# A change to a kernel

A Trainium2 kernel in Tile for eight cores. Each change is traced through the code before it is run; then its result is given, and at the end why.

## The inputs

From the reference program:

~~~python
D_MODEL = 1024
BATCH = 1
SEQ = 512
DEPTH = 2
GRID_W = 64
CTX_LEN = 256
N_MIXERS = 2
EXPAND = 2
D_BRANCH = EXPAND * D_MODEL
FNET_GROUPS = 8
FNET_GROUP_DIM = D_BRANCH // FNET_GROUPS
RET_QK_DIM = 256
RET_HEADS = D_MODEL // RET_QK_DIM
RET_V_DIM = D_BRANCH // RET_HEADS
RET_CHUNK = 128
RET_IN_DIM = 2 * RET_HEADS * RET_QK_DIM + 2 * D_BRANCH
ROPE_BASE = 10000.0
EPS = 1e-6
N_FNET_LAYERS = (DEPTH + 1) // 2
N_RET_LAYERS = DEPTH // 2
kernel_name = 'hybrid_fnet_retention_dit_trunk'
_drawn_inputs = setup_float32
def setup_float32(seed: int = 0) -> dict:
    key = jax.random.key(0)
    ks = jax.random.split(key, 16)
    f32 = jnp.float32
    nrm = lambda k, s: jax.random.normal(k, s, f32)
    return {
        'x': nrm(ks[0], (BATCH, SEQ, D_MODEL)),
        'c': nrm(ks[1], (BATCH, D_MODEL)),
        'ctx': nrm(ks[2], (BATCH, CTX_LEN, D_MODEL)),
        'c_ctx': nrm(ks[3], (D_MODEL,)),
        'norm_g': 1.0 + 0.02 * nrm(ks[4], (DEPTH, D_MODEL)),
        'ada_w': nrm(ks[5], (DEPTH, D_MODEL, 3 * D_MODEL)) * (0.5 * D_MODEL ** -0.5),
        'ada_b': 0.01 * nrm(ks[6], (DEPTH, 3 * D_MODEL)),
        'fnet_w_in': nrm(ks[7], (N_FNET_LAYERS, D_MODEL, 2 * D_BRANCH)) * D_MODEL ** -0.5,
        'fnet_w_out': nrm(ks[8], (N_FNET_LAYERS, D_BRANCH, D_MODEL)) * D_BRANCH ** -0.5,
        'ret_w_in': nrm(ks[9], (N_RET_LAYERS, D_MODEL, RET_IN_DIM)) * D_MODEL ** -0.5,
        'ret_w_out': nrm(ks[10], (N_RET_LAYERS, D_BRANCH, D_MODEL)) * D_BRANCH ** -0.5,
        'ret_decay': (-5.0 - jnp.arange(RET_HEADS, dtype=f32))[None, None, :]
                     + 0.1 * nrm(ks[11], (N_RET_LAYERS, 2, RET_HEADS)),
        'final_g': 1.0 + 0.02 * nrm(ks[12], (D_MODEL,)),
    }
def setup_float32(seed=0):
    import zlib
    import numpy as np
    out = dict(_drawn_inputs(seed))
    spreads = {}
    factors = {'norm_g': 6.865, 'ada_b': 4.977, 'final_g': 2.888}
    for name, (base, spread) in spreads.items():
        noise = np.random.default_rng([zlib.crc32(name.encode()), seed]).standard_normal(out[name].shape)
        drawn = base * np.exp(spread * noise) if base else spread * noise
        out[name] = __import__('jax').numpy.asarray(drawn.astype(out[name].dtype))
    for name, factor in factors.items():
        out[name] = (out[name] * factor).astype(out[name].dtype)
    return out
def setup_inputs():
    return {k: jnp.asarray(v).astype(jnp.bfloat16) for k, v in setup_float32(0).items()}
~~~

## The kernel

This version passes the check below.

~~~python
import numpy as np
import ml_dtypes
from concourse import mybir, bass
BF = mybir.dt.bfloat16
F32 = mybir.dt.float32
AF = mybir.ActivationFunctionType
OP = mybir.AluOpType
AX = mybir.AxisListType
G8 = [list(range(8))]
EPS = 1e-6
L, LC, D = 512, 256, 1024
ALL = ("core_a", "core_b", "hbm")
def input_shard_spec():
    return {
        "x": (None, None, ALL),
        "ctx": (None, None, ALL),
        "c": (None, ALL),
        "c_ctx": (ALL,),
        "ada_w": (None, ALL, None),
        "fnet_w_out": (None, ALL, None),
        "ret_decay": (None, None, ("core_a", "core_b")),
    }
def _rdft(n):
    l = np.arange(n)[:, None].astype(np.float64)
    kc = np.arange(n // 2 + 1)[None, :]
    ks = np.arange(1, n // 2)[None, :]
    return np.concatenate([np.cos(2 * np.pi * l * kc / n), np.sin(2 * np.pi * l * ks / n)], axis=1) / np.sqrt(n)
def _bf(a):
    return np.ascontiguousarray(a).astype(ml_dtypes.bfloat16)
def _consts():
    p = np.arange(128)
    fl = _rdft(L).reshape(4, 128, L).transpose(1, 0, 2)
    fc = _rdft(LC).reshape(2, 128, LC).transpose(1, 0, 2)
    ch = np.arange(256)[:, None].astype(np.float64)
    d = np.arange(256)[None, :]
    cd = np.concatenate([np.cos(2 * np.pi * ch * d / 256), np.sin(2 * np.pi * ch * d / 256)], axis=1) / 16.0
    cd = cd.reshape(2, 128, 512).transpose(1, 0, 2)
    ident = np.eye(128)
    rot = np.zeros((128, 128))
    rot[p[:64] + 64, p[:64]] = -1.0
    rot[p[:64], p[:64] + 64] = 1.0
    quad = (p[:, None] % 32 == p[None, :] % 32).astype(np.float64)
    small = np.concatenate([ident, rot, quad], axis=1)
    f = 10000.0 ** (-(p % 64) / 64.0)
    pos = np.arange(512)
    rope = np.zeros((8, 128, 2, 512))
    for c in range(8):
        ang = (pos // 64 if c % 2 == 0 else pos % 64)[None, :] * f[:, None]
        rope[c, :, 0], rope[c, :, 1] = np.cos(ang), np.sin(ang)
    return _bf(fl), _bf(fc), _bf(cd), _bf(small), _bf(rope)
def kernel(tc, ins, outs):
    nc = tc.nc
    fl_c, fc_c, cd_c, small_c, rope_c = _consts()
    fl_d = nc.inline_tensor(fl_c, name="k_fl")
    fc_d = nc.inline_tensor(fc_c, name="k_fc")
    cd_d = nc.inline_tensor(cd_c, name="k_cd")
    small_d = nc.inline_tensor(small_c, name="k_small")
    rope_d = nc.inline_tensor(rope_c, name="k_rope")
    out = outs[0]
    V, S, PE, G = nc.vector, nc.scalar, nc.tensor, nc.gpsimd
    ld = nc.sync.dma_start
    ET = mybir.EngineType
    order_all = {ET.PE, ET.Activation, ET.DVE, ET.Pool, ET.SP}
    with tc.sbuf_pool(name="sb", bufs=1) as sb, tc.psum_pool(name="ps", bufs=8) as pp, tc.manual_schedule(engines=order_all):
        cnt = [0]
        pairs = (("hl", "qk_all0"), ("adaw0", "Pm"), ("adaw1", "qk_all1"), ("wu0", "h1h0"), ("wz0", "h1h1"), ("fl", "h1c"),
                 ("hc", "kc_all"), ("wo0", "h1p0"), ("osrcc", "osrcb"), ("odst2", "o_all0"), ("odst0", "o_all1"),
                 ("odst1", "h1p1"), ("wi", "t1"), ("Dc2", "qkp"), ("un", "v"), ("xo", "fsrc0"), ("xn", "fsrc1"))
        share = {n: a for a, b in pairs for n in (a, b)}
        def T(shape, dt=BF, name=None):
            cnt[0] += 1
            name = name or f"t{cnt[0]}"
            return sb.tile(shape, dt, name=name, tag=share.get(name, name))
        def PS():
            return pp.tile([128, 512], F32, name="ps", tag="ps")
        def mm(o, lhsT, rhs, start, stop, **kw):
            PE.matmul(o, lhsT=lhsT, rhs=rhs, start=start, stop=stop, **kw)
        def bcast(items):
            with tc.collective(replica_groups=G8, shared_outs=[i[0] for i in items], sems=len(items)) as cc:
                ns = [cc.remote_dma_broadcast_einops(dst, src, remote_sem=sem, **{kind: pat})
                      for sem, (dst, src, kind, pat) in zip(cc.sems, items)]
                for sem, n, it in zip(cc.sems, ns, items):
                    cc.wait_inc(sem, n, acquire=[it[0]])
        AG = ("repeat", "R p f -> S p R f")
        A2A = ("rearrange", "R p S f -> S p R f")
        LNEXP = "natural_log_exp_and_others"
        def evac(eng, out_ap, ps_ap, scale=None, bias=None):
            if eng == "s":
                if scale is None:
                    S.copy(out_ap, ps_ap)
                elif bias is None:
                    S.mul(out_ap, ps_ap, scale)
                else:
                    S.activation(out_ap, ps_ap, AF.Identity, bias=bias, scale=scale)
            else:
                if scale is None:
                    V.tensor_copy(out_ap, ps_ap)
                elif bias is None:
                    V.tensor_scalar_mul(out_ap, ps_ap, scale)
                else:
                    V.tensor_scalar(out_ap, ps_ap, scale, bias, OP.mult, OP.add)
        def warm(n):
            ps = PS()
            for _ in range(n):
                mm(ps[:], ones[:], wsrc[:], True, True)
        def rsqrt(dst, src, scale, shape, nm):
            t = T([128, *shape], F32, "ln" + nm)
            S.activation(t[:], src, AF.Ln, scale=scale, bias=epst[:])
            S.activation(dst, t[:], AF.Exp, scale=-0.5)
        craw = T([128, 2], BF, "craw")
        xo = T([128, 6, 128], BF, "xo")
        adaw = [T([128, 3072], BF, f"adaw{i}") for i in range(2)]
        dec = T([128, 2], BF, "dec")
        ld(out=xo[:, 0:4], in_=ins["x"][0].rearrange("(p t) c -> p t c", t=4))
        ld(out=xo[:, 4:6], in_=ins["ctx"][0].rearrange("(p t) c -> p t c", t=2))
        S.dma_start(out=craw[:, 0:1], in_=ins["c"][0, :].rearrange("(p o) -> p o", o=1))
        ld(out=adaw[0][:], in_=ins["ada_w"][0])
        S.dma_start(out=craw[:, 1:2], in_=ins["c_ctx"][:].rearrange("(p o) -> p o", o=1))
        S.dma_start(out=dec[:], in_=ins["ret_decay"][0, :, :].rearrange("d o -> o d").to_broadcast([128, 2]))
        S.preload_act_table_set("silu_and_others")
        small = T([128, 384], BF, "small")
        ident, rot, quad = small[:, 0:128], small[:, 128:256], small[:, 256:384]
        brow = T([64, 128], BF, "brow")
        ones = T([128, 128], BF, "ones")
        epst = T([128, 1], F32, "epst")
        V.memset(ones[:], 1.0)
        wsrc = T([128, 512], BF, "wsrc")
        V.memset(wsrc[:], 0.0)
        V.memset(epst[:], EPS)
        wi = T([128, 896], mybir.dt.int32, "wi")
        G.iota(wi[:], pattern=[[1, 896]], base=-384, channel_multiplier=-1)
        pid = nc.sync.partition_id()
        pidv = V.partition_id()
        wu0 = T([128, 8, 256], BF, "wu0")
        wz0 = T([128, 8, 256], BF, "wz0")
        fl = T([128, 4, L], BF, "fl")
        fc = T([128, 2, LC], BF, "fc")
        cd = T([128, 2, 512], BF, "cd")
        wo0 = T([128, 2, D], BF, "wo0")
        wf = ins["fnet_w_in"]
        sil = T([128, 2], BF, "sil")
        S.activation(sil[:], craw[:], AF.Silu)
        S.preload_act_table_set(LNEXP)
        ssq = T([128, 6], F32, "ssq")
        ssa = T([128, 8, 6], F32, "ssa")
        junk = T([128, 128], BF, "junk")
        for t in range(6):
            V.scalar_tensor_tensor(junk[:], xo[:, t], 1.0, xo[:, t], OP.mult, OP.mult, accum_out=ssq[:, t : t + 1])
        V.memset(small[0:1, 0:2], 0.0)
        ld(out=small[:], in_=small_d[:, :])
        ld(out=wu0[:], in_=wf[0, :, bass.ds(pid * 256, 256)].rearrange("(k p) c -> p k c", p=128))
        ld(out=brow[0:48, :], in_=ins["ada_b"].rearrange("i (b p) -> (i b) p", p=128))
        ld(out=brow[48:64, :], in_=ins["norm_g"].rearrange("i (b p) -> (i b) p", p=128))
        bcast([(ssa[:], ssq[:], *AG)])
        W = T([128, 896], F32, "W")
        V.tensor_copy(W[:], wi[:])
        def ada_partial(i):
            ps = PS()
            for b in range(24):
                mm(ps[:, 2 * b : 2 * b + 2], adaw[i][:, 128 * b : 128 * b + 128], sil[:], True, True)
            return ps
        def ada_finish(i, red):
            m = T([128, 24, 2], F32, f"mod{i}")
            V.tensor_tensor(m[:], red, bia[:, 24 * i : 24 * i + 24, None].to_broadcast([128, 24, 2]), OP.add)
            V.scalar_tensor_tensor(m[:, 8:16, :], m[:, 8:16, :], 1.0, bia[:, 48 + 8 * i : 56 + 8 * i, None].to_broadcast([128, 8, 2]), OP.add, OP.mult)
            return m
        warm(3)
        psa = ada_partial(0)
        reds = T([128, 6], F32, "reds")
        V.tensor_reduce(reds[:], ssa[:].rearrange("p r f -> p f r"), AX.X, OP.add)
        rs = T([128, 6], F32, "rs")
        rsqrt(rs[:], reds[:], 1.0 / D, [6], "r0")
        xn = T([128, 6, 128], BF, "xn")
        for t in (4, 5, 0, 1, 2, 3):
            if t in (5, 1, 3):
                S.mul(xn[:, t], xo[:, t], rs[:, t : t + 1])
            else:
                V.tensor_scalar_mul(xn[:, t], xo[:, t], rs[:, t : t + 1])
        part0 = T([128, 48], F32, "part0")
        V.tensor_copy(part0[:], psa[:, 0:48])
        all0 = T([128, 8, 48], F32, "all0")
        pnc, pnl = PS(), PS()
        for t in range(2):
            mm(pnc[:, 128 * t : 128 * t + 128], xn[:, 4 + t], ident, True, True)
        for t in range(4):
            mm(pnl[:, 128 * t : 128 * t + 128], xn[:, t], ident, True, True)
        psb = PS()
        mm(psb[:, 0:64], brow[:], ident[0:64, 0:64], True, True)
        psxl, psxc = PS(), PS()
        for t in range(4):
            mm(psxl[:, 128 * t : 128 * t + 128], xo[:, t], ident, True, True)
        for t in range(2):
            mm(psxc[:, 128 * t : 128 * t + 128], xo[:, 4 + t], ident, True, True)
        warm(2)
        hs = T([128, 768], BF, "hs")
        V.tensor_copy(hs[:, 512:768].rearrange("p (q t) -> p q t", t=2), pnc[:, 0:256].rearrange("p (t q) -> p q t", t=2))
        S.copy(hs[:, 0:512].rearrange("p (q t) -> p q t", t=4), pnl[:].rearrange("p (t q) -> p q t", t=4))
        V.memset(wz0[0:1, 0, 0:2], 0.0)
        ld(out=wz0[:], in_=wf[0, :, bass.ds(pid * 256 + 2048, 256)].rearrange("(k p) c -> p k c", p=128))
        hl = T([128, 8, 512], BF, "hl")
        hc = T([128, 8, 256], BF, "hc")
        bcast([(all0[:], part0[:], *AG), (hc[:], hs[:, 512:768], *AG), (hl[:, :, 0:256], hs[:, 0:256], *AG)])
        bia = T([128, 64], F32, "bia")
        V.tensor_copy(bia[:], psb[:, 0:64])
        xsrc = T([128, 8, 96], BF, "xsrc")
        xres = T([128, 8, 96], BF, "xres")
        e2 = T([128, 2], F32, "e2")
        lg = T([128, 2], F32, "lg")
        S.activation(e2[:], dec[:], AF.Exp, scale=float(np.log(2.0)))
        S.activation(lg[:], e2[:], AF.Ln, scale=-1.0, bias=1.0)
        S.copy(xsrc[:, :, 0:32].rearrange("p s (j t) -> p s j t", t=2), psxc[:, 0:256].rearrange("p (t s j) -> p s j t", t=2, s=8))
        for h in range(2):
            v4 = psxl[:].rearrange("p (t h s j) -> p h s j t", t=4, h=2, s=8)[:, h]
            S.copy(xsrc[:, :, 32 + 32 * h : 64 + 32 * h].rearrange("p s (j t) -> p s j t", t=4), v4)
        bcast([(hl[:, :, 256:512], hs[:, 256:512], *AG), (xres[:], xsrc[:], *A2A)])
        red0 = T([128, 48], F32, "red0")
        V.tensor_reduce(red0[:], all0[:].rearrange("p r f -> p f r"), AX.X, OP.add)
        mod0 = ada_finish(0, red0[:].rearrange("p (b c) -> p b c", c=2))
        def modulate(h, c):
            for k in range(8):
                evac("vvs"[k % 3], h[:, k], h[:, k], mod0[:, 8 + k, c : c + 1], mod0[:, k, c : c + 1])
        G.memset(fc[0:1, 0, 0:2], 0.0)
        ld(out=fc[:], in_=fc_d[:, :, :])
        ld(out=cd[:], in_=cd_d[:, :, :])
        ld(out=fl[:], in_=fl_d[:, :, :])
        ld(out=wo0[:], in_=ins["fnet_w_out"][0].rearrange("(t p) c -> p t c", p=128))
        ld(out=adaw[1][:], in_=ins["ada_w"][1])
        wr = ins["ret_w_in"]
        wq1 = T([128, 8, 128], BF, "wq1")
        wk1 = T([128, 8, 128], BF, "wk1")
        wv1 = T([128, 8, 256], BF, "wv1")
        wz1 = T([128, 8, 256], BF, "wz1")
        rope = T([128, 2, 512], BF, "rope")
        ld(out=wk1[:], in_=wr[0, :, bass.ds(pid * 128 + 1024, 128)].rearrange("(k p) c -> p k c", p=128))
        ld(out=wv1[:], in_=wr[0, :, bass.ds(pid * 256 + 2048, 256)].rearrange("(k p) c -> p k c", p=128))
        ld(out=wq1[:], in_=wr[0, :, bass.ds(pid * 128, 128)].rearrange("(k p) c -> p k c", p=128))
        wo1 = T([128, 16, D], BF, "wo1")
        def ld_wo1(*ks):
            for k in ks:
                ld(out=wo1[:, k], in_=ins["ret_w_out"][0, 128 * k : 128 * k + 128, :])
        ld_wo1(0, 1)
        LN16 = float(np.log(16.0))
        b4 = T([128, 4], F32, "b4")
        V.memset(b4[:, 3:4], -LN16)
        Dc = T([128, 2, 640], F32, "Dc")
        Dc2 = T([128, 640], F32, "Dc2")
        t1 = T([128, 896], F32, "t1")
        Dl = T([128, 2, 896], F32, "Dl")
        def tables_a():
            V.tensor_scalar(b4[:, 0:1], lg[:, 0:1], 256.0, -LN16, OP.mult, OP.add)
            V.tensor_scalar(b4[:, 1:2], lg[:, 1:2], 512.0, -LN16, OP.mult, OP.add)
            V.tensor_scalar_mul(b4[:, 2:3], lg[:, 1:2], -1.0)
        def tables_b():
            S.activation(Dc[:, 0], W[:, 256:896], AF.Exp, scale=lg[:, 0:1], bias=b4[:, 0:1])
            S.activation(Dc2[:], W[:, 256:896], AF.Exp, scale=b4[:, 2:3], bias=b4[:, 1:2])
        def tables_c():
            V.tensor_scalar_mul(t1[:], W[:], lg[:, 0:1])
            V.scalar_tensor_tensor(t1[:], W[:], b4[:, 2:3], t1[:], OP.mult, OP.min)
            V.tensor_tensor(Dc[:, 0], Dc[:, 0], Dc2[:], OP.add)
        def tables_d():
            S.activation(Dl[:, 0], t1[:], AF.Exp, bias=b4[:, 3:4])
        def tables_e():
            V.scalar_tensor_tensor(Dl[:, 0, 384:512], ident, 1.0 / 16.0, Dl[:, 0, 384:512], OP.mult, OP.add)
            V.tensor_copy(Dl[:, 1, 0:768], Dl[:, 0, 128:896])
            V.tensor_copy(Dc[:, 1, 0:512], Dc[:, 0, 128:640])
        un = T([128, 6, 256], BF, "un")
        szl = T([128, 2, 512], BF, "szl")
        szc = T([128, 2, 256], BF, "szc")
        def u_pair(h, o, t, e):
            ps = PS()
            for i in range(2):
                for k in range(8):
                    mm(ps[:, 256 * i : 256 * i + 256], h[:, k, o + 128 * i : o + 128 * i + 128], wu0[:, k], k == 0, k == 7)
            evac(e, un[:, t : t + 2].rearrange("p t c -> p (t c)"), ps[:])
        def z_part(h, sz, m, n, between=None):
            ps = PS()
            for k in range(8):
                if k == 4 and between:
                    between()
                mm(ps[:, 0:n], wz0[:, k, 128 * m : 128 * m + 128], h[:, k, :], k == 0, k == 7)
            S.activation(sz[:, m], ps[:, 0:n], AF.Silu)
        def seq_dft(f, t0, nt, n, m, pt, e):
            ps = PS()
            for t in range(nt):
                mm(ps[:, 0:n], un[:, t0 + t, 128 * m : 128 * m + 128], f[:, t], t == 0, t == nt - 1)
            evac(e, pt[:, m], ps[:, 0:n])
        def ch_dft(pt, m, n, sz, gT, late=False):
            h = n // 2
            ps = PS()
            for kk in range(2):
                mm(ps[:, 0 : h + 1], cd[:, kk, 128 * m : 128 * m + 128], pt[:, kk, 0 : h + 1], kk == 0, kk == 1)
            for kk in range(2):
                mm(ps[:, h + 1 : n], cd[:, kk, 256 + 128 * m : 384 + 128 * m], pt[:, kk, h + 1 : n], kk == 0, kk == 1)
            ab = T([128, n], BF, f"ab{n}{m}")
            S.copy(ab[:], ps[:, 0:n])
            y = T([128, n], BF, f"y{n}{m}")
            V.tensor_copy(y[:, 0 : h + 1 : h], ab[:, 0 : h + 1 : h])
            V.tensor_tensor(y[:, 1:h], ab[:, 1:h], ab[:, h + 1 : n], OP.subtract)
            V.tensor_tensor(y[:, h + 1 : n][:, ::-1], ab[:, 1:h], ab[:, h + 1 : n], OP.add)
            gate = lambda: V.tensor_tensor(gT[:, m], y[:], sz[:, m], OP.mult)
            return gate if late else gate()
        def out0(gT, o, c, src, groups=(0, 1)):
            for g in groups:
                cts = range(4 * g, 4 * g + 4)
                pss = [PS() for _ in cts]
                for kk in range(2):
                    for ct, ps in zip(cts, pss):
                        mm(ps[:, 0:256], wo0[:, kk, 128 * ct : 128 * ct + 128], gT[:, kk, o : o + 256], kk == 0, kk == 1)
                for ct, ps in zip(cts, pss):
                    evac("sv"[ct % 2], src[:, :, ct, :], ps[:, 0:256].rearrange("p (s w) -> p s w", s=8), mod0[:, 16 + ct, c : c + 1])
        odst = [T([128, 8, 256], BF, f"odst{i}") for i in range(3)]
        ptl = T([128, 2, 512], BF, "ptl")
        ptc = T([128, 2, 256], BF, "ptc")
        gl = T([128, 2, 512], BF, "gl")
        gc = T([128, 2, 256], BF, "gc")
        flat2 = lambda s: s[:].rearrange("p s c w -> p s (c w)")
        modulate(hc, 1)
        u_pair(hc, 0, 4, "v")
        tables_a()
        modulate(hl[:, :, 0:256], 0)
        tables_b()
        modulate(hl[:, :, 256:512], 0)
        S.preload_act_table_set("silu_and_others")
        z_part(hc, szc, 0, 256)
        z_part(hc, szc, 1, 256)
        u_pair(hl, 0, 0, "v")
        u_pair(hl, 256, 2, "v")
        for m in range(2):
            seq_dft(fc, 4, 2, 256, m, ptc, "sv"[m])
        tables_c()
        z_part(hl, szl, 0, 512)
        for m in range(2):
            ch_dft(ptc, m, 256, szc, gc)
        for m in range(2):
            seq_dft(fl, 0, 4, 512, m, ptl, "sv"[m])
        srcc = T([128, 8, 8, 32], BF, "osrcc")
        out0(gc, 0, 1, srcc)
        ps1 = ada_partial(1)
        part1 = T([128, 48], F32, "part1")
        V.tensor_copy(part1[:], ps1[:, 0:48])
        all1 = T([128, 8, 48], F32, "all1")
        bcast([(odst[2][:], flat2(srcc), *A2A), (all1[:], part1[:], *AG)])
        ch_dft(ptl, 0, 512, szl, gl)
        fin1 = ch_dft(ptl, 1, 512, szl, gl, late=True)
        z_part(hl, szl, 1, 512)
        S.preload_act_table_set(LNEXP)
        red1 = T([128, 48], F32, "red1")
        V.tensor_reduce(red1[:], all1[:].rearrange("p r f -> p f r"), AX.X, OP.add)
        mod1 = ada_finish(1, red1[:].rearrange("p (b c) -> p b c", c=2))
        gk = T([128, 8, 32], BF, "gk")
        V.tensor_copy(gk[:], mod1[:, 16:24, 0:1].to_broadcast([128, 8, 32]))
        fin1()
        h1c = T([128, 8, 8, 32], BF, "h1c")
        h1h = [T([128, 8, 8, 32], BF, f"h1h{i}") for i in range(2)]
        h1p = [T([128, 8, 256], BF, f"h1p{i}") for i in range(3)]
        x1r = [T([128, 256], F32, f"x1r{i}") for i in range(2)]
        def x1_sum(i):
            xo_ = 0 if i == 2 else 32 + 32 * i
            ps = PS()
            mm(ps[:, 0:256].rearrange("p (k w) -> p k w", k=8), ident, xres[:, :, xo_ : xo_ + 32], True, False)
            for r in range(8):
                mm(ps[:, 0:256], ident, odst[i][:, r, :], False, r == 7)
            sq = T([128, 256], BF, f"sq1_{i}")
            S.activation(sq[:], ps[:, 0:256], AF.Square)
            return ps, sq
        def x1_scale(i, ps):
            c = 1 if i == 2 else 0
            xs = T([128, 8, 32], F32, f"xs{i}")
            V.tensor_tensor(xs[:], ps[:, 0:256].rearrange("p (k w) -> p k w", k=8), mod1[:, 8:16, c : c + 1].to_broadcast([128, 8, 32]), OP.mult)
            return xs
        def h1_scale(i, sq):
            ps2 = PS()
            for k in range(8):
                mm(ps2[:, 0:32], ones[:], sq[:, 32 * k : 32 * k + 32], k == 0, k == 7)
            rb = T([128, 32], F32, f"rb{i}")
            rsqrt(rb[:], ps2[:, 0:32], 1.0 / D, [32], f"r1{i}")
            return rb
        def h1_make(i, xs, rb):
            c = 1 if i == 2 else 0
            h1 = T([128, 8, 32], BF, f"h1_{i}")
            V.tensor_tensor(xs[:], xs[:], rb[:, None, :].to_broadcast([128, 8, 32]), OP.mult)
            V.tensor_tensor(h1[:], xs[:], mod1[:, 0:8, c : c + 1].to_broadcast([128, 8, 32]), OP.add)
            return h1
        G.memset(wz1[0:1, 0, 0:2], 0.0)
        ld(out=wz1[:], in_=wr[0, :, bass.ds(pid * 256 + 4096, 256)].rearrange("(k p) c -> p k c", p=128))
        ld(out=rope[:], in_=rope_d[bass.ds(pid, 1), :, :, :].rearrange("o p s n -> (o p) s n"))
        fg = T([128, 256], BF, "fg")
        for q in range(4):
            ld(out=fg[32 * q : 32 * q + 32, :], in_=ins["final_g"][256 * q : 256 * q + 256].rearrange("(o c) -> o c", o=1).to_broadcast([32, 256]))
        ld_wo1(2, 3, 4)
        flat = lambda a: a[:].rearrange("p r k w -> p r (k w)")
        srcA = T([128, 8, 8, 32], BF, "osrca")
        srcB = T([128, 8, 8, 32], BF, "osrcb")
        psx, sqx = x1_sum(2)
        out0(gl, 0, 0, srcA, (0,))
        rbx = h1_scale(2, sqx)
        out0(gl, 0, 0, srcA, (1,))
        h1 = h1_make(2, x1_scale(2, psx), rbx)
        out0(gl, 256, 0, srcB)
        bcast([(odst[0][:], flat2(srcA), *A2A), (flat(h1c), h1[:].rearrange("p k w -> p (k w)"), *AG), (odst[1][:], flat2(srcB), *A2A)])
        kc = T([128, 256], BF, "kc")
        kc_all = T([128, 8, 256], BF, "kc_all")
        v = T([128, 6, 256], BF, "v")
        def repack(i, src):
            V.tensor_copy(h1p[i][:].rearrange("p k (r w) -> p k r w", r=8), src[:].rearrange("p r k w -> p k r w"))
        def v_pair(i, t, between=None):
            ps = PS()
            for a in range(2):
                for k in range(8):
                    if between and (a, k) == (0, 4):
                        between()
                    mm(ps[:, 256 * a : 256 * a + 256], h1p[i][:, k, 128 * a : 128 * a + 128], wv1[:, k], k == 0, k == 7)
            evac("s", v[:, t : t + 2].rearrange("p t c -> p (t c)"), ps[:])
        gtr = T([128, 256], F32, "gtr")
        psg = PS()
        for k in range(8):
            q = k // 2
            mm(psg[32 * q : 32 * q + 32, 128 * (k % 2) : 128 * (k % 2) + 128], gk[:, k], ident, True, True, tile_position=(0, 32 * q))
        S.copy(gtr[:], psg[:, 0:256])
        X0 = x1_sum(0)
        xs0 = x1_scale(0, X0[0])
        repack(2, h1c)
        pskc = PS()
        rb0 = h1_scale(0, X0[1])
        h10 = h1_make(0, xs0, rb0)
        for k in range(8):
            mm(pskc[:, 0:256], wk1[:, k], h1c[:, :, k, :], k == 0, k == 7)
        evac("s", kc[:], pskc[:, 0:256])
        tables_d()
        X1 = x1_sum(1)
        xs1 = x1_scale(1, X1[0])
        rb1 = []
        v_pair(2, 4, between=lambda: rb1.append(h1_scale(1, X1[1])))
        h11 = h1_make(1, xs1, rb1[0])
        V.memset(wo1[0:1, 5, 0:2], 0.0)
        ld_wo1(5, 6, 7, 8)
        S.preload_act_table_set("silu_and_others")
        AGh = [(flat(h1h[i]), h[:].rearrange("p k w -> p (k w)"), *AG) for i, h in ((0, h10), (1, h11))]
        bcast([AGh[0], (kc_all[:], kc[:], *AG), AGh[1]])
        xb = [T([128, 8, 32], BF, f"xb{i}") for i in range(2)]
        for b, X in zip(xb, (X0, X1)):
            V.tensor_copy(b[:], X[0][:, 0:256].rearrange("p (k w) -> p k w", k=8))
        def x1_rows(i):
            psr = PS()
            for k in range(8):
                q = k // 2
                mm(psr[32 * q : 32 * q + 32, 128 * (k % 2) : 128 * (k % 2) + 128], xb[i][:, k], ident, True, True, tile_position=(0, 32 * q))
            V.tensor_copy(x1r[i][:], psr[:, 0:256])
        qk = T([128, 2, 2, 256], BF, "qk")
        qk_all = [T([128, 8, 512], BF, f"qk_all{i}") for i in range(2)]
        sz1 = T([128, 2, 512], BF, "sz1")
        def proj(w_, i):
            ps = PS()
            for k in range(8):
                mm(ps[:, 0:256], w_[:, k], h1h[i][:, :, k, :], k == 0, k == 7)
            qc = T([128, 256], BF)
            qs = T([128, 256], BF)
            V.tensor_tensor(qc[:], ps[:, 0:256], rope[:, 0, 256 * i : 256 * i + 256], OP.mult)
            V.tensor_tensor(qs[:], ps[:, 0:256], rope[:, 1, 256 * i : 256 * i + 256], OP.mult)
            return qc, qs
        def rope_mm(p, o):
            ps = PS()
            mm(ps[:, 0:256], ident, p[0][:], True, False)
            mm(ps[:, 0:256], rot, p[1][:], False, True)
            S.copy(o, ps[:, 0:256])
        def z1_part(i):
            ps = PS()
            for m in range(2):
                for k in range(8):
                    mm(ps[:, 256 * m : 256 * m + 256], wz1[:, k, 128 * m : 128 * m + 128], h1h[i][:, :, k, :], k == 0, k == 7)
            S.activation(sz1[:, :, 256 * i : 256 * i + 256], ps[:].rearrange("p (m n) -> p m n", m=2), AF.Silu)
        flatq = lambda i: (qk_all[i][:], qk[:, i].rearrange("p a n -> p (a n)"), *AG)
        peer = (pidv // 2) * 2 + ((pidv + 1) % 2)
        qkp = T([128, 2, 2, 256], BF, "qkp")
        kcp = T([128, 256], BF, "kcp")
        pk0 = proj(wk1, 0)
        pq0 = proj(wq1, 0)
        rope_mm(pk0, qk[:, 0, 1])
        pk1 = proj(wk1, 1)
        rope_mm(pq0, qk[:, 0, 0])
        pq1 = proj(wq1, 1)
        rope_mm(pk1, qk[:, 1, 1])
        repack(0, h1h[0])
        repack(1, h1h[1])
        z1_part(0)
        rope_mm(pq1, qk[:, 1, 0])
        bcast([flatq(0), flatq(1)])
        G.memset(wo1[0:1, 9, 0:2], 0.0)
        ld_wo1(*range(9, 16))
        v_pair(0, 0)
        tables_e()
        for i in range(2):
            x1_rows(i)
        V.tensor_copy(kcp[:], kc_all[:, bass.ds(peer, 1), :].rearrange("p o f -> p (o f)"))
        V.tensor_copy(qkp[:, 0].rearrange("p a n -> p (a n)"), qk_all[0][:, bass.ds(peer, 1), :].rearrange("p o f -> p (o f)"))
        z1_part(1)
        V.tensor_copy(qkp[:, 1].rearrange("p a n -> p (a n)"), qk_all[1][:, bass.ds(peer, 1), :].rearrange("p o f -> p (o f)"))
        Pm = T([128, 6, 512], BF, "Pm")
        def scores(i, t):
            ps = PS()
            for s_ in range(2):
                tt = t + 1 - s_
                for j, (a, ac) in enumerate(((qk, kc), (qkp, kcp))):
                    key = ac[:, 128 * (tt - 4) : 128 * (tt - 3)] if t >= 4 else a[:, tt // 2, 1, 128 * (tt % 2) : 128 * (tt % 2) + 128]
                    mm(ps[:, 256 * s_ : 256 * s_ + 256], key, a[:, i, 0], j == 0, j == 1)
            o = (256 - 128 * t if t < 4 else 0) + 256 * i
            V.tensor_tensor(Pm[:, t : t + 2, 256 * i : 256 * i + 256], ps[:].rearrange("p (s n) -> p s n", s=2), (Dl if t < 4 else Dc)[:, :, o : o + 256], OP.mult)
        fsrc = [T([128, 8, 96], BF, f"fsrc{i}") for i in range(2)]
        fdst = [T([128, 8, 96], BF, f"fdst{i}") for i in range(2)]
        order = (4, 5, 0, 1, 2, 3)
        slot = (1, 0, 3, 2, 5, 4)
        def pv(i, between=None):
            sqs = []
            for m in range(2):
                ps = PS()
                for j, t in enumerate(order):
                    mm(ps[:, 0:256], v[:, t, 128 * m : 128 * m + 128], Pm[:, slot[t], 256 * i : 256 * i + 256], j == 0, j == 5)
                sq = T([128, 256], BF, f"sqv{i}{m}")
                S.activation(sq[:], ps[:, 0:256], AF.Square)
                sqs.append(sq)
                if m == 1 and between:
                    between()
                V.tensor_tensor(fsrc[i][:, :, 32 * m : 32 * m + 32], ps[:, 0:256].rearrange("p (s w) -> p s w", s=8), sz1[:, m, 256 * i : 256 * i + 256].rearrange("p (s w) -> p s w", s=8), OP.mult)
            return sqs
        def head_ss(i, sqs):
            ps = PS()
            for m in range(2):
                mm(ps[:, 0:256], ones[:], sqs[m][:], m == 0, m == 1)
            (V.tensor_copy if i else S.copy)(fsrc[i][:, :, 64:96], ps[:, 0:256].rearrange("p (s w) -> p s w", s=8))
        hrs = []
        def head_sum(i):
            fd = fdst[i][:].rearrange("p (h a) f -> p h a f", a=2)
            hr = T([128, 4, 32], F32, f"hr{i}")
            V.tensor_tensor(hr[:], fd[:, :, 0, 64:96], fd[:, :, 1, 64:96], OP.add)
            hrs.append(hr)
        def head_rs(i):
            hrb = T([128, 4, 32], BF, f"hrb{i}")
            rsqrt(hrb[:], hrs[i][:], 1.0 / 512, [4, 32], f"h{i}")
            hrs[i] = hrb
        def head_gate(i):
            fd = fdst[i][:].rearrange("p (h a) f -> p h a f", a=2)
            gs = T([128, 4, 4, 32], BF, f"gs{i}")
            for a in range(2):
                V.tensor_tensor(gs[:, :, 2 * a : 2 * a + 2, :], fd[:, :, a, 0:64].rearrange("p h (m w) -> p h m w", m=2), hrs[i][:, :, None, :].to_broadcast([128, 4, 2, 32]), OP.mult)
            return gs
        quadf = T([128, 128], F32, "quadf")
        V.tensor_copy(quadf[:], quad)
        for t in (4, 0, 2):
            scores(0, t)
        v_pair(1, 2)
        S.preload_act_table_set(LNEXP)
        scores(1, 4)
        s0 = pv(0)
        scores(1, 0)
        head_ss(0, s0)
        bcast([(fdst[0][:], fsrc[0][:], *A2A)])
        scores(1, 2)
        s1 = pv(1, between=lambda: head_sum(0))
        head_rs(0)
        head_ss(1, s1)
        g0 = head_gate(0)
        warm(2)
        bcast([(fdst[1][:], fsrc[1][:], *A2A)])
        o_all = [T([128, 8, 256], BF, f"o_all{i}") for i in range(2)]
        ks = [4 * h + 2 * a + m for a in range(2) for h in range(4) for m in range(2)]
        def out1(gs, pso, lo, hi):
            for k in ks[lo:hi]:
                for q in range(4):
                    mm(pso[32 * q : 32 * q + 32, 0:256], gs[:, k // 4, k % 4, :], wo1[:, k, 256 * q : 256 * q + 256], k == ks[0], k == ks[15], tile_position=(0, 32 * q), skip_group_check=True)
        def final_a(i, pso):
            x2 = T([128, 256], F32, f"x2{i}")
            V.tensor_tensor(x2[:], pso[:, 0:256], gtr[:], OP.mult)
            V.tensor_tensor(x2[:], x2[:], x1r[i][:], OP.add)
            fsq = T([128, 1], F32, f"fsq{i}")
            jk = T([128, 256], BF, f"jk{i}")
            S.activation(jk[:], x2[:], AF.Square, accum_out=fsq[:])
            return x2, fsq
        def final_b(i, x2, fsq):
            ps = PS()
            mm(ps[:, 0:1], quadf[:], fsq[:], True, True)
            fr = T([128, 1], F32, f"fr{i}")
            rsqrt(fr[:], ps[:, 0:1], 1.0 / D, [1], f"f{i}")
            o_sb = T([128, 256], BF, f"o_sb{i}")
            V.scalar_tensor_tensor(o_sb[:], x2[:], fr[:], fg[:], OP.mult, OP.mult)
            return o_sb
        def store(i):
            for q in range(4):
                (nc.sync if q % 2 == 0 else nc.scalar).dma_start(
                    out=out[0, 256 * i : 256 * i + 256, 256 * q : 256 * q + 256].rearrange("(r t) c -> t r c", t=32),
                    in_=o_all[i][32 * q : 32 * q + 32],
                )
        p0, p1 = PS(), PS()
        out1(g0, p0, 0, 16)
        head_sum(1)
        head_rs(1)
        g1 = head_gate(1)
        f0 = final_a(0, p0)
        out1(g1, p1, 0, 12)
        o0 = final_b(0, *f0)
        bcast([(o_all[0][:], o0[:], *AG)])
        out1(g1, p1, 12, 16)
        f1 = final_a(1, p1)
        o1 = final_b(1, *f1)
        bcast([(o_all[1][64 * h : 64 * h + 64], o1[64 * h : 64 * h + 64, :], *AG) for h in range(2)])
        store(0)
        store(1)
~~~

## The check

Each version is built for the chip and then run in the instruction-level simulator with its race detector on. The run must end, and the outputs must be finite and agree with the reference within bounds. A version can fail by a data race, a semaphore race, a deadlock, NaN or inf, wrong values, a read of memory that it has not written, or a refusal by the build. The simulator fills memory that was never written with NaN and refuses most reads of bytes that still belong to an earlier tile. Tile gives a tile its slot at its first write; tiles of one tag take their slots in the order in which the code first writes them, while other ready work may be reordered; a deadlock over slots is found when the kernel is built. The race detector takes semaphore waits and drains, with what follows from them, as order. Queue order serves between TensorE's matmuls and transposes, except in the row-tile case below; on another engine it does not order a compute instruction's write after an earlier compute instruction's read, whatever the distance. It also counts as data races, when nothing orders them, two engines on one PSUM bank and 32-partition quadrant, reads included; two matmuls from different row tiles of one tiling mode into one bank and quadrant; and two Pool instructions in which different Q7 cores both read or both write the same 16 partitions, the cores being counted from each operand's start partition. A wait on an engine's compute instruction covers its earlier compute instructions. Most reads of SBUF or PSUM bytes last written under another tensor's name are refused, padding included.

## Change 1, to the kernel above

~~~diff
--- before.py
+++ after.py
@@ -13,7 +13,6 @@
 def input_shard_spec():
     return {
         "x": (None, None, ALL),
-        "ctx": (None, None, ALL),
         "c": (None, ALL),
         "c_ctx": (ALL,),
         "ada_w": (None, ALL, None),
@@ -35,12 +34,11 @@
     d = np.arange(256)[None, :]
     cd = np.concatenate([np.cos(2 * np.pi * ch * d / 256), np.sin(2 * np.pi * ch * d / 256)], axis=1) / 16.0
     cd = cd.reshape(2, 128, 512).transpose(1, 0, 2)
-    ident = np.eye(128)
     rot = np.zeros((128, 128))
     rot[p[:64] + 64, p[:64]] = -1.0
     rot[p[:64], p[:64] + 64] = 1.0
     quad = (p[:, None] % 32 == p[None, :] % 32).astype(np.float64)
-    small = np.concatenate([ident, rot, quad], axis=1)
+    small = np.concatenate([rot, quad], axis=1)
     f = 10000.0 ** (-(p % 64) / 64.0)
     pos = np.arange(512)
     rope = np.zeros((8, 128, 2, 512))
@@ -63,7 +61,7 @@
     order_all = {ET.PE, ET.Activation, ET.DVE, ET.Pool, ET.SP}
     with tc.sbuf_pool(name="sb", bufs=1) as sb, tc.psum_pool(name="ps", bufs=8) as pp, tc.manual_schedule(engines=order_all):
         cnt = [0]
-        pairs = (("hl", "qk_all0"), ("adaw0", "Pm"), ("adaw1", "qk_all1"), ("wu0", "h1h0"), ("wz0", "h1h1"), ("fl", "h1c"),
+        pairs = (("hl", "qk_all0"), ("adaw0a", "Pm"), ("adaw0b", "wq1"), ("cx", "wv1"), ("adaw1", "qk_all1"), ("wu0", "h1h0"), ("wz0", "h1h1"), ("fl", "h1c"),
                  ("hc", "kc_all"), ("wo0", "h1p0"), ("osrcc", "osrcb"), ("odst2", "o_all0"), ("odst0", "o_all1"),
                  ("odst1", "h1p1"), ("wi", "t1"), ("Dc2", "qkp"), ("un", "v"), ("xo", "fsrc0"), ("xn", "fsrc1"))
         share = {n: a for a, b in pairs for n in (a, b)}
@@ -108,19 +106,32 @@
             S.activation(t[:], src, AF.Ln, scale=scale, bias=epst[:])
             S.activation(dst, t[:], AF.Exp, scale=-0.5)
         craw = T([128, 2], BF, "craw")
-        xo = T([128, 6, 128], BF, "xo")
-        adaw = [T([128, 3072], BF, f"adaw{i}") for i in range(2)]
+        xo = T([128, 4, 128], BF, "xo")
+        cx = T([128, 2, 1024], BF, "cx")
+        adaw0a = T([128, 2048], BF, "adaw0a")
+        adaw0b = T([128, 1024], BF, "adaw0b")
+        adaw1 = T([128, 3072], BF, "adaw1")
         dec = T([128, 2], BF, "dec")
-        ld(out=xo[:, 0:4], in_=ins["x"][0].rearrange("(p t) c -> p t c", t=4))
-        ld(out=xo[:, 4:6], in_=ins["ctx"][0].rearrange("(p t) c -> p t c", t=2))
+        wu0 = T([128, 8, 256], BF, "wu0")
+        wz0 = T([128, 8, 256], BF, "wz0")
+        brow = T([64, 128], BF, "brow")
+        wf = ins["fnet_w_in"]
+        wu_src = lambda k: wf[0, 128 * k : 128 * k + 512, bass.ds(pid * 256, 256)].rearrange("(k p) c -> p k c", p=128)
+        ld(out=xo[:], in_=ins["x"][0].rearrange("(p t) c -> p t c", t=4))
         S.dma_start(out=craw[:, 0:1], in_=ins["c"][0, :].rearrange("(p o) -> p o", o=1))
-        ld(out=adaw[0][:], in_=ins["ada_w"][0])
+        ld(out=adaw0a[:], in_=ins["ada_w"][0, :, 0:2048])
         S.dma_start(out=craw[:, 1:2], in_=ins["c_ctx"][:].rearrange("(p o) -> p o", o=1))
+        for t in range(2):
+            ld(out=cx[:, t], in_=ins["ctx"][0, 128 * t : 128 * t + 128, :])
         S.dma_start(out=dec[:], in_=ins["ret_decay"][0, :, :].rearrange("d o -> o d").to_broadcast([128, 2]))
         S.preload_act_table_set("silu_and_others")
-        small = T([128, 384], BF, "small")
-        ident, rot, quad = small[:, 0:128], small[:, 128:256], small[:, 256:384]
-        brow = T([64, 128], BF, "brow")
+        small = T([128, 256], BF, "small")
+        rot, quad = small[:, 0:128], small[:, 128:256]
+        pid = nc.sync.partition_id()
+        pidv = V.partition_id()
+        ld(out=wu0[:, 0:4], in_=wu_src(0))
+        S.dma_start(out=brow[0:48, :], in_=ins["ada_b"].rearrange("i (b p) -> (i b) p", p=128))
+        S.dma_start(out=brow[48:64, :], in_=ins["norm_g"].rearrange("i (b p) -> (i b) p", p=128))
         ones = T([128, 128], BF, "ones")
         epst = T([128, 1], F32, "epst")
         V.memset(ones[:], 1.0)
@@ -129,102 +140,120 @@
         V.memset(epst[:], EPS)
         wi = T([128, 896], mybir.dt.int32, "wi")
         G.iota(wi[:], pattern=[[1, 896]], base=-384, channel_multiplier=-1)
-        pid = nc.sync.partition_id()
-        pidv = V.partition_id()
-        wu0 = T([128, 8, 256], BF, "wu0")
-        wz0 = T([128, 8, 256], BF, "wz0")
+        ident = T([128, 128], BF, "ident")
         fl = T([128, 4, L], BF, "fl")
         fc = T([128, 2, LC], BF, "fc")
         cd = T([128, 2, 512], BF, "cd")
         wo0 = T([128, 2, D], BF, "wo0")
-        wf = ins["fnet_w_in"]
+        W = T([128, 896], F32, "W")
+        V.tensor_copy(W[:], wi[:])
+        V.tensor_scalar(ident[:], W[:, 384:512], 0.0, None, OP.is_equal)
+        ident = ident[:]
         sil = T([128, 2], BF, "sil")
         S.activation(sil[:], craw[:], AF.Silu)
         S.preload_act_table_set(LNEXP)
-        ssq = T([128, 6], F32, "ssq")
-        ssa = T([128, 8, 6], F32, "ssa")
-        junk = T([128, 128], BF, "junk")
-        for t in range(6):
-            V.scalar_tensor_tensor(junk[:], xo[:, t], 1.0, xo[:, t], OP.mult, OP.mult, accum_out=ssq[:, t : t + 1])
-        V.memset(small[0:1, 0:2], 0.0)
-        ld(out=small[:], in_=small_d[:, :])
-        ld(out=wu0[:], in_=wf[0, :, bass.ds(pid * 256, 256)].rearrange("(k p) c -> p k c", p=128))
-        ld(out=brow[0:48, :], in_=ins["ada_b"].rearrange("i (b p) -> (i b) p", p=128))
-        ld(out=brow[48:64, :], in_=ins["norm_g"].rearrange("i (b p) -> (i b) p", p=128))
-        bcast([(ssa[:], ssq[:], *AG)])
-        W = T([128, 896], F32, "W")
-        V.tensor_copy(W[:], wi[:])
-        def ada_partial(i):
-            ps = PS()
-            for b in range(24):
-                mm(ps[:, 2 * b : 2 * b + 2], adaw[i][:, 128 * b : 128 * b + 128], sil[:], True, True)
-            return ps
-        def ada_finish(i, red):
-            m = T([128, 24, 2], F32, f"mod{i}")
-            V.tensor_tensor(m[:], red, bia[:, 24 * i : 24 * i + 24, None].to_broadcast([128, 24, 2]), OP.add)
-            V.scalar_tensor_tensor(m[:, 8:16, :], m[:, 8:16, :], 1.0, bia[:, 48 + 8 * i : 56 + 8 * i, None].to_broadcast([128, 8, 2]), OP.add, OP.mult)
+        ssq = T([128, 4], F32, "ssq")
+        ssa = T([128, 8, 4], F32, "ssa")
+        junk = T([128, 512], BF, "junk")
+        junk2 = T([128, 512], BF, "junk2")
+        for t in range(4):
+            V.scalar_tensor_tensor(junk[:, 0:128], xo[:, t], 1.0, xo[:, t], OP.mult, OP.mult, accum_out=ssq[:, t : t + 1])
+        def ada_partial(ps, w_, b0, n):
+            for b in range(n):
+                mm(ps[:, 2 * (b0 + b) : 2 * (b0 + b) + 2], w_[:, 128 * b : 128 * b + 128], sil[:], True, True)
+        def ada_finish(i, red, lo=0, hi=24, m=None):
+            m = m or T([128, 24, 2], F32, f"mod{i}")
+            V.tensor_tensor(m[:, lo:hi], red, bia[:, 24 * i + lo : 24 * i + hi, None].to_broadcast([128, hi - lo, 2]), OP.add)
+            if lo == 0:
+                V.scalar_tensor_tensor(m[:, 8:16, :], m[:, 8:16, :], 1.0, bia[:, 48 + 8 * i : 56 + 8 * i, None].to_broadcast([128, 8, 2]), OP.add, OP.mult)
             return m
+        warm(5)
+        psa = PS()
+        ada_partial(psa, adaw0a, 0, 16)
+        psb = PS()
+        mm(psb[:, 0:64], brow[:], ident[0:64, 0:64], True, True)
+        part0 = T([128, 32], F32, "part0")
+        all0 = T([128, 8, 32], F32, "all0")
+        sc2 = T([128, 2, 2], F32, "sc2")
+        bia = T([128, 64], F32, "bia")
+        reds = T([128, 4], F32, "reds")
+        rs = T([128, 4], F32, "rs")
+        rc = T([128, 2], F32, "rc")
+        S.copy(part0[:], psa[:, 0:32])
+        bcast([(ssa[:], ssq[:], *AG), (all0[:], part0[:], *AG)])
+        V.scalar_tensor_tensor(junk[:], cx[:, 0, 0:512], 1.0, cx[:, 0, 0:512], OP.mult, OP.mult, accum_out=sc2[:, 0, 0:1])
+        V.memset(wu0[0:1, 4, 0:2], 0.0)
+        ld(out=wu0[:, 4:8], in_=wu_src(4))
+        S.activation(junk2[:], cx[:, 0, 512:1024], AF.Square, accum_out=sc2[:, 1, 0:1])
+        V.tensor_copy(bia[:], psb[:, 0:64])
+        V.scalar_tensor_tensor(junk[:], cx[:, 1, 0:512], 1.0, cx[:, 1, 0:512], OP.mult, OP.mult, accum_out=sc2[:, 0, 1:2])
+        S.activation(junk2[:], cx[:, 1, 512:1024], AF.Square, accum_out=sc2[:, 1, 1:2])
+        V.tensor_reduce(reds[:], ssa[:].rearrange("p r f -> p f r"), AX.X, OP.add)
+        V.tensor_tensor(sc2[:, 0], sc2[:, 0], sc2[:, 1], OP.add)
+        rsqrt(rs[:], reds[:], 1.0 / D, [4], "r0")
+        rsqrt(rc[:], sc2[:, 0], 1.0 / D, [2], "rc")
+        V.memset(wz0[0:1, 0, 0:2], 0.0)
+        ld(out=wz0[:], in_=wf[0, :, bass.ds(pid * 256 + 2048, 256)].rearrange("(k p) c -> p k c", p=128))
+        red0 = T([128, 32], F32, "red0")
+        V.tensor_reduce(red0[:], all0[:].rearrange("p r f -> p f r"), AX.X, OP.add)
+        mod0 = ada_finish(0, red0[:].rearrange("p (b c) -> p b c", c=2), 0, 16)
+        dg = T([128, 2, 128], BF, "dg")
+        for t in range(2):
+            V.tensor_scalar_mul(dg[:, t], ident, rc[:, t : t + 1])
+        xn = T([128, 4, 128], BF, "xn")
+        for t in range(4):
+            G.tensor_scalar_mul(xn[:, t], xo[:, t], rs[:, t : t + 1])
+        hl = T([128, 8, 512], BF, "hl")
+        hc = T([128, 8, 256], BF, "hc")
+        hs = T([128, 512], BF, "hs")
+        un = T([128, 6, 256], BF, "un")
         warm(3)
-        psa = ada_partial(0)
-        reds = T([128, 6], F32, "reds")
-        V.tensor_reduce(reds[:], ssa[:].rearrange("p r f -> p f r"), AX.X, OP.add)
-        rs = T([128, 6], F32, "rs")
-        rsqrt(rs[:], reds[:], 1.0 / D, [6], "r0")
-        xn = T([128, 6, 128], BF, "xn")
-        for t in (4, 5, 0, 1, 2, 3):
-            if t in (5, 1, 3):
-                S.mul(xn[:, t], xo[:, t], rs[:, t : t + 1])
-            else:
-                V.tensor_scalar_mul(xn[:, t], xo[:, t], rs[:, t : t + 1])
-        part0 = T([128, 48], F32, "part0")
-        V.tensor_copy(part0[:], psa[:, 0:48])
-        all0 = T([128, 8, 48], F32, "all0")
-        pnc, pnl = PS(), PS()
-        for t in range(2):
-            mm(pnc[:, 128 * t : 128 * t + 128], xn[:, 4 + t], ident, True, True)
+        pst = [PS() for _ in range(4)]
+        for k in range(8):
+            p = pst[2 * (k // 4) + k % 2][:, 256 * (k // 2 % 2) : 256 * (k // 2 % 2) + 256]
+            for t in range(2):
+                mm(p[:, 128 * t : 128 * t + 128], cx[:, t, 128 * k : 128 * k + 128], dg[:, t], True, True)
+            evac("vs"[k % 2], hc[:, k], p, mod0[:, 8 + k, 1:2], mod0[:, k, 1:2])
+        pnl = PS()
         for t in range(4):
             mm(pnl[:, 128 * t : 128 * t + 128], xn[:, t], ident, True, True)
-        psb = PS()
-        mm(psb[:, 0:64], brow[:], ident[0:64, 0:64], True, True)
-        psxl, psxc = PS(), PS()
-        for t in range(4):
-            mm(psxl[:, 128 * t : 128 * t + 128], xo[:, t], ident, True, True)
-        for t in range(2):
-            mm(psxc[:, 128 * t : 128 * t + 128], xo[:, 4 + t], ident, True, True)
-        warm(2)
-        hs = T([128, 768], BF, "hs")
-        V.tensor_copy(hs[:, 512:768].rearrange("p (q t) -> p q t", t=2), pnc[:, 0:256].rearrange("p (t q) -> p q t", t=2))
-        S.copy(hs[:, 0:512].rearrange("p (q t) -> p q t", t=4), pnl[:].rearrange("p (t q) -> p q t", t=4))
-        V.memset(wz0[0:1, 0, 0:2], 0.0)
-        ld(out=wz0[:], in_=wf[0, :, bass.ds(pid * 256 + 2048, 256)].rearrange("(k p) c -> p k c", p=128))
-        hl = T([128, 8, 512], BF, "hl")
-        hc = T([128, 8, 256], BF, "hc")
-        bcast([(all0[:], part0[:], *AG), (hc[:], hs[:, 512:768], *AG), (hl[:, :, 0:256], hs[:, 0:256], *AG)])
-        bia = T([128, 64], F32, "bia")
-        V.tensor_copy(bia[:], psb[:, 0:64])
-        xsrc = T([128, 8, 96], BF, "xsrc")
-        xres = T([128, 8, 96], BF, "xres")
+        hv = lambda h: (hs[:, 256 * h : 256 * h + 256].rearrange("p (q t) -> p q t", t=4), pnl[:].rearrange("p (t q) -> p q t", t=4)[:, 64 * h : 64 * h + 64])
+        V.tensor_copy(*hv(0))
+        S.copy(*hv(1))
+        bcast([(hl[:, :, 0:256], hs[:, 0:256], *AG), (hl[:, :, 256:512], hs[:, 256:512], *AG)])
+        psu = [PS(), PS()]
+        for k in range(8):
+            for i in range(2):
+                mm(psu[i][:, 0:256], hc[:, k, 128 * i : 128 * i + 128], wu0[:, k], k == 0, k == 7)
+        V.tensor_copy(un[:, 4], psu[0][:, 0:256])
+        S.copy(un[:, 5], psu[1][:, 0:256])
         e2 = T([128, 2], F32, "e2")
         lg = T([128, 2], F32, "lg")
         S.activation(e2[:], dec[:], AF.Exp, scale=float(np.log(2.0)))
         S.activation(lg[:], e2[:], AF.Ln, scale=-1.0, bias=1.0)
-        S.copy(xsrc[:, :, 0:32].rearrange("p s (j t) -> p s j t", t=2), psxc[:, 0:256].rearrange("p (t s j) -> p s j t", t=2, s=8))
-        for h in range(2):
-            v4 = psxl[:].rearrange("p (t h s j) -> p h s j t", t=4, h=2, s=8)[:, h]
-            S.copy(xsrc[:, :, 32 + 32 * h : 64 + 32 * h].rearrange("p s (j t) -> p s j t", t=4), v4)
-        bcast([(hl[:, :, 256:512], hs[:, 256:512], *AG), (xres[:], xsrc[:], *A2A)])
-        red0 = T([128, 48], F32, "red0")
-        V.tensor_reduce(red0[:], all0[:].rearrange("p r f -> p f r"), AX.X, OP.add)
-        mod0 = ada_finish(0, red0[:].rearrange("p (b c) -> p b c", c=2))
+        V.memset(adaw0b[0:1, 0:2], 0.0)
+        ld(out=adaw0b[:], in_=ins["ada_w"][0, :, 2048:3072])
+        xsrc = T([128, 8, 64], BF, "xsrc")
+        xres = T([128, 8, 64], BF, "xres")
+        def raw_x():
+            psxl = PS()
+            for t in range(4):
+                mm(psxl[:, 128 * t : 128 * t + 128], xo[:, t], ident, True, True)
+            for h in range(2):
+                v4 = psxl[:].rearrange("p (t h s j) -> p h s j t", t=4, h=2, s=8)[:, h]
+                S.copy(xsrc[:, :, 32 * h : 32 + 32 * h].rearrange("p s (j t) -> p s j t", t=4), v4)
         def modulate(h, c):
             for k in range(8):
                 evac("vvs"[k % 3], h[:, k], h[:, k], mod0[:, 8 + k, c : c + 1], mod0[:, k, c : c + 1])
         G.memset(fc[0:1, 0, 0:2], 0.0)
         ld(out=fc[:], in_=fc_d[:, :, :])
+        ld(out=small[:], in_=small_d[:, :])
         ld(out=cd[:], in_=cd_d[:, :, :])
         ld(out=fl[:], in_=fl_d[:, :, :])
         ld(out=wo0[:], in_=ins["fnet_w_out"][0].rearrange("(t p) c -> p t c", p=128))
-        ld(out=adaw[1][:], in_=ins["ada_w"][1])
+        cown = T([32, 1024], BF, "cown")
+        ld(out=cown[:], in_=ins["ctx"][0, bass.ds(pid * 32, 32), :])
+        ld(out=adaw1[:], in_=ins["ada_w"][1])
         wr = ins["ret_w_in"]
         wq1 = T([128, 8, 128], BF, "wq1")
         wk1 = T([128, 8, 128], BF, "wk1")
@@ -263,7 +292,6 @@
             V.scalar_tensor_tensor(Dl[:, 0, 384:512], ident, 1.0 / 16.0, Dl[:, 0, 384:512], OP.mult, OP.add)
             V.tensor_copy(Dl[:, 1, 0:768], Dl[:, 0, 128:896])
             V.tensor_copy(Dc[:, 1, 0:512], Dc[:, 0, 128:640])
-        un = T([128, 6, 256], BF, "un")
         szl = T([128, 2, 512], BF, "szl")
         szc = T([128, 2, 256], BF, "szc")
         def u_pair(h, o, t, e):
@@ -314,8 +342,6 @@
         gl = T([128, 2, 512], BF, "gl")
         gc = T([128, 2, 256], BF, "gc")
         flat2 = lambda s: s[:].rearrange("p s c w -> p s (c w)")
-        modulate(hc, 1)
-        u_pair(hc, 0, 4, "v")
         tables_a()
         modulate(hl[:, :, 0:256], 0)
         tables_b()
@@ -323,6 +349,13 @@
         S.preload_act_table_set("silu_and_others")
         z_part(hc, szc, 0, 256)
         z_part(hc, szc, 1, 256)
+        raw_x()
+        psg0 = PS()
+        ada_partial(psg0, adaw0b, 0, 8)
+        part0g = T([128, 16], F32, "part0g")
+        all0g = T([128, 8, 16], F32, "all0g")
+        S.copy(part0g[:], psg0[:, 0:16])
+        bcast([(all0g[:], part0g[:], *AG), (xres[:], xsrc[:], *A2A)])
         u_pair(hl, 0, 0, "v")
         u_pair(hl, 256, 2, "v")
         for m in range(2):
@@ -334,8 +367,12 @@
         for m in range(2):
             seq_dft(fl, 0, 4, 512, m, ptl, "sv"[m])
         srcc = T([128, 8, 8, 32], BF, "osrcc")
+        red0g = T([128, 16], F32, "red0g")
+        V.tensor_reduce(red0g[:], all0g[:].rearrange("p r f -> p f r"), AX.X, OP.add)
+        ada_finish(0, red0g[:].rearrange("p (b c) -> p b c", c=2), 16, 24, mod0)
         out0(gc, 0, 1, srcc)
-        ps1 = ada_partial(1)
+        ps1 = PS()
+        ada_partial(ps1, adaw1, 0, 24)
         part1 = T([128, 48], F32, "part1")
         V.tensor_copy(part1[:], ps1[:, 0:48])
         all1 = T([128, 8, 48], F32, "all1")
@@ -355,11 +392,14 @@
         h1p = [T([128, 8, 256], BF, f"h1p{i}") for i in range(3)]
         x1r = [T([128, 256], F32, f"x1r{i}") for i in range(2)]
         def x1_sum(i):
-            xo_ = 0 if i == 2 else 32 + 32 * i
-            ps = PS()
-            mm(ps[:, 0:256].rearrange("p (k w) -> p k w", k=8), ident, xres[:, :, xo_ : xo_ + 32], True, False)
+            ps = PS()
+            if i == 2:
+                for k in range(8):
+                    mm(ps[:, 32 * k : 32 * k + 32], cown[:, 128 * k : 128 * k + 128], ident[0:32, 0:32], True, False, skip_group_check=True)
+            else:
+                mm(ps[:, 0:256].rearrange("p (k w) -> p k w", k=8), ident, xres[:, :, 32 * i : 32 * i + 32], True, False)
             for r in range(8):
-                mm(ps[:, 0:256], ident, odst[i][:, r, :], False, r == 7)
+                mm(ps[:, 0:256], ident, odst[i][:, r, :], False, r == 7, skip_group_check=i == 2)
             sq = T([128, 256], BF, f"sq1_{i}")
             S.activation(sq[:], ps[:, 0:256], AF.Square)
             return ps, sq
~~~

### Trace

1. Hunks in order.
- Shard spec: `ctx` is no longer sharded, so every core sees [256, 1024].
- `_consts`: `ident` leaves `small`, which becomes [128, 256].
- Tags: `adaw0` splits into `adaw0a` (with `Pm`) and `adaw0b` (with `wq1`); `cx` shares with `wv1`.
- Loads: `xo` has 4 blocks, `cx` holds whole ctx rows, `wu0` loads in halves, and `brow` moves to the ScalarE queue.
- Front: `ident` comes from `W`; ctx statistics are local (`sc2`, `rc`); `dg` is a scaled diagonal; `xn` moves to Pool; `hc` is computed by matmul; `all0` has 32 columns; `xres` has 64 columns; `cown` is [32, 1024].
- Middle: `un` moves up; `modulate(hc, 1)` and its `u_pair` go; the gate third of layer 0 becomes `psg0`, `part0g`, `all0g`.
- `x1_sum`: for i == 2, eight K=32 matmuls open the bank.

2. Is `ident` right? `W[p, j] = j - 384 - p`, so `W[:, 384:512]` is j - p, and `is_equal` with 0.0 gives 1 on the diagonal. `ident = ident[:]` rebinds before every use in `dg`, `psb` and the closures. `rot` and `quad` are slices 0:128 and 128:256, matching the new concatenation, and `ld(out=small[:]...)` precedes their readers. This closes.

3. Does `hc` have the right layout? `cx[:, t]` holds tokens 128t+p. For k=0, t=0 the lhsT is tokens by channels 0..127 and the rhs is diag(rc), so the output is channels by tokens 0..127. For k=7, t=1 it is channels 896..1023 and tokens 128..255. Banks: k=0,2 use `pst[0]`, k=1,3 `pst[1]`, k=4,6 `pst[2]`, k=5,7 `pst[3]`. Even k is evacuated by VectorE and odd k by ScalarE, so each bank has one reader engine, and dependencies are kept per bank. Each matmul is a closed group that never adds, so bits cleared by a later start cost nothing. Scale and bias use mod0 columns 8+k and k, which are inside the 0:16 already finished.

4. Are the statistics complete? `sc2[:, 0, t]` holds channels 0:512 and `sc2[:, 1, t]` channels 512:1024; both are written for t=0,1 before the add. `rc` then scales by 1/D over 1024 channels. `reds` reads `ssa` [8, 4], received with a wait. The Pool ops on `xn` read and write all 128 partitions, each core its own 16, with a [P, 1] scalar in SBUF; no PSUM operand appears. This is legal.

5. Is the gate third ready in time? `ada_finish(0, ..., 0, 16)` writes 0:16 and applies the norm to 8:16. The second call writes 16:24 with `red0g`, 8 blocks by 2, before `out0(gc, ...)` reads `mod0[:, 16 + ct]`. It closes there.

6. Can slots deadlock? `wq1` waits for `adaw0b`, whose last reader is `ada_partial(psg0, ...)`. On SP the load of `wq1` sits after the loads of `wz0`, `adaw0b` and `fc`. TensorE reaches `psg0` after `z_part(hc, ...)`, which needs `hc` and `wz0`, both issued earlier. The hl broadcast is also earlier in code. `wv1` waits for `cx`, last read by the hc matmuls. No cycle appears.

7. Does SBUF still fit? Bytes per partition, shared tags once.
- Shared tags: hl 8192, adaw0a/Pm 6144, adaw1 8192, wu0, wz0, fl, hc, wo0 at 4096 each, osrcc 4096, three odst 12288, wi 3584, Dc2 2560, un 3072, xo and xn 1536 each: 71680.
- W 3584, wo1 32768, Dc 5120, Dl 7168, wk1 2048, wq1 2048, wv1 4096, wz1 4096, rope 2048: 134656.
- osrca, h1p2, cd, fc, ptl, ptc, gl, gc, szl, szc: 20480, giving 155136. ab and y: 6144, giving 161280.
- x1r, xs, h1, sq1: 8192; xb, qk, sz1, eight qc/qs, kc, kcp, gtr, fg, gk: 12288, giving 181760.
- Early small tiles 2432, statistics and mods 4256, dg/hs/xsrc/xres/cown and neighbours 5792, gathers 2560, rb with its logs 768, the tail 14528: 212096.
About 208 KiB is about 212,800, so about 700 bytes remain; it fits by that page's figure.

8. Does `cown` line up with `odst[2]`? Core s needs tokens 32s..32s+31. The load takes `bass.ds(pid * 32, 32)`, and `srcc` splits its 256 columns as (s w) with w=32. The matmul has lhsT [32, 128] and rhs `ident[0:32, 0:32]`, so it puts channels of block k by 32 tokens in columns 32k..32k+31. Shapes and values agree.

9. Does the accumulation keep those values? The new lines are `mm(ps[:, 32 * k : 32 * k + 32], cown[...], ident[0:32, 0:32], True, False, skip_group_check=True)` for k=0..7, then `mm(ps[:, 0:256], ident, odst[i][:, r, :], False, ...)`. All land in one bank on 128 partitions, that is, four quadrants. The Trainium skill's PSUM page says a matmul with `first_mm` clears the written bits of the whole 2 KiB bank in the quadrants it writes, not just its own columns.
- k=0: all bits clear, then 0..31 set.
- k=1: all clear again, including 0..31; 32..63 set.
- k=4: only 128..159 set.
- k=7: only 224..255 set; the data in 0..223 remain, with clear bits.
- r=0, start False: columns 0..223 are overwritten with `odst[2][:, 0]`; columns 224..255 add.
- r=1..7 add everywhere.
So channels 0..895 of the ctx residual are lost and only block 7 keeps it. The replaced code used one start over all 256 columns, which set every bit. `skip_group_check=i == 2` also turns off the group check on exactly these matmuls, so nothing printed refuses it.

10. Does the loss reach the output? `ps` from `x1_sum(2)` feeds `sq`, `rbx`, `x1_scale(2, psx)` and `h1`, gathered into `h1c`. From there `kc` and `v[:, 4:6]` enter `scores` for t=4 and `pv`, on every core. The residual has unit size, so the ctx keys and values change broadly, and latent tokens with non-negligible `Dc` change with them. Everything stays finite: overwritten data are written data.

11. Remaining: is the K=32 against K=128 write a PE race? All eight starts use row tile 0 and the rest the full array, so no two row tiles of one tiling mode share the bank. `raw_x` takes `xo` before `fsrc0` reuses its slot, and the `xres` slices 32*i match `xsrc`.

12. Weighing: the only fault found is step 9, certain on every schedule, with no earlier race, refusal or stale read in the printed lines. The forecast is a completed run with finite but wrong values; the doubt is whether the ctx share of the output exceeds the bound.

Verdict before the run: it gives wrong values (chance of passing: 6 in 100).

### Result

The version passed the check.

## Why change 1 passed

A near version read memory that it had not written, or went out of bounds:

~~~text
concourse.bass_interp.WorkerFailure: Worker process crashed during simulation: 1 (exit code 1), 2 (exit code 1), 3 (exit code 1), 4 (exit code 1), 5 (exit code 1), 6 (exit code 1), 7 (exit code 1), 8 (exit code 1)
Worker 1 raised RuntimeError: Attempt to read data for sbuf tensor ssa_148 (id: 29) accessed memory that's uninitialized
(The other workers' errors are in this exception's `raised`, and on stderr.)
~~~

From that version to this one:

~~~diff
--- before.py
+++ after.py
@@ -181,4 +181,5 @@
         rc = T([128, 2], F32, "rc")
         S.copy(part0[:], psa[:, 0:32])
+        bcast([(ssa[:], ssq[:], *AG), (all0[:], part0[:], *AG)])
         V.scalar_tensor_tensor(junk[:], cx[:, 0, 0:512], 1.0, cx[:, 0, 0:512], OP.mult, OP.mult, accum_out=sc2[:, 0, 0:1])
         V.memset(wu0[0:1, 4, 0:2], 0.0)
@@ -190,5 +191,4 @@
         V.tensor_reduce(reds[:], ssa[:].rearrange("p r f -> p f r"), AX.X, OP.add)
         V.tensor_tensor(sc2[:, 0], sc2[:, 0], sc2[:, 1], OP.add)
-        bcast([(ssa[:], ssq[:], *AG), (all0[:], part0[:], *AG)])
         rsqrt(rs[:], reds[:], 1.0 / D, [4], "r0")
         rsqrt(rc[:], sc2[:, 0], 1.0 / D, [2], "rc")
~~~

The easiest place to break was the receipt of the gathered statistics. `V.tensor_reduce(reds[:], ssa[:]...)` reads a buffer that only the collective fills. The line that keeps it right is `bcast([(ssa[:], ssq[:], *AG), (all0[:], part0[:], *AG)])`, placed ahead of that reduce. Inside it, `cc.wait_inc(sem, n, acquire=[it[0]])` executes nothing by default; it declares a count, and this core's later reads and writes of the acquired buffer wait for it.

In the near version the same call stood after the reduce. The reduce was then an earlier read with no count to wait for and no writer before it. Its message fits exactly: `sbuf tensor ssa_148` "accessed memory that's uninitialized". `all0` was not exposed there, since `red0` is reduced after both positions. `all0g` is safe likewise: its `bcast` precedes the `red0g` reduce.

The other risk, eight `True` starts in one bank in `x1_sum(2)`, is not explained by the run. The PSUM page says each `first_mm` clears the bits of the whole 2 KiB bank in the quadrants written, so on trn2 channels 0 to 895 of the ctx residual should be overwritten. The simulator follows the written bits of PSUM, so the bounds most likely absorbed the loss; no run separates this from the sums having been kept, and the pass does not show that the chip keeps them.

The trace in hindsight. Steps 10 and 12 carried the wrong forecast. Step 9 read the PSUM page correctly for `ident[0:32, 0:32], True, False, skip_group_check=True`, and the pass does not show its overwrite to be false. Step 10 then said the ctx keys and values "change broadly" without a size.

The printed code gave reason for doubt. `srcc` carries a branch fed by inputs whose `norm_g` was multiplied by 6.865, so a unit residual may be the smaller part of the ctx sum. That sum reaches the output only through decayed `Dc` scores, the head normalisation and a gate. Whether this fits the bounds cannot be settled from the print, so step 12's "certain on every schedule" covered the overwrite at most, not a failed check.

Step 4 closed `ssa` with "received with a wait" and quoted neither the `bcast` nor its place before the reduce, which is the point that decided the near version.

To carry over. When a collective or its reader is moved, check that the call declaring `acquire=` on the destination stands in the code before the first read of that buffer. Before forecasting wrong values from a lost PSUM term, estimate how much of the output that term carries.
